# A change to a kernel

A Trainium2 kernel in Tile. Each change is traced through the code before it is run; then its result is given, and at the end why.

## The inputs

From the reference program:

~~~python
D_MODEL = 1024
BATCH = 1
SEQ = 1024
DEPTH = 1
CHUNK = 64
D_MIX = D_MODEL
LRU_WIDTH = D_MIX // 4
LRU_HEADS = 4
LRU_HEAD_DIM = LRU_WIDTH // LRU_HEADS
CONV_WIDTH = 4
LRU_C = 8.0
FOX_WIDTH = D_MIX // 2
FOX_HEAD_DIM = 64
FOX_HEADS = FOX_WIDTH // FOX_HEAD_DIM
Q_BLOCK = 128
RWKV_WIDTH = D_MIX - LRU_WIDTH - FOX_WIDTH
RWKV_HEAD_DIM = 64
RWKV_HEADS = RWKV_WIDTH // RWKV_HEAD_DIM
DECAY_RANK = 32
AAA_RANK = 32
GATE_RANK = 64
N_GROUPS = 4
EXPERTS_PER_GROUP = 4
N_EXPERTS = N_GROUPS * EXPERTS_PER_GROUP
TOP_K = 2
D_EXPERT = 256
NORM_EPS = 1e-6
GN_EPS = 64e-5
LRU_COLS = 2 * LRU_WIDTH
FOX_COLS = 3 * FOX_WIDTH + FOX_HEADS
RWKV_COLS = 3 * RWKV_WIDTH + DECAY_RANK + AAA_RANK + GATE_RANK
D_IN = LRU_COLS + FOX_COLS + RWKV_COLS
kernel_name = 'hybrid_rglru_fox_rwkv7_hiermoe'
~~~

The reference program's inputs, by name, type and shape:

~~~text
x: float32 [1, 1024, 1024]
norm1_g: float32 [1, 1024]
w_in: float32 [1, 1024, 2952]
conv_w: float32 [1, 4, 256]
conv_b: float32 [1, 256]
lru_wa: float32 [1, 4, 64, 64]
lru_ba: float32 [1, 256]
lru_wx: float32 [1, 4, 64, 64]
lru_bx: float32 [1, 256]
lru_lambda: float32 [1, 256]
lru_norm_g: float32 [1, 256]
fox_fb: float32 [1, 8]
fox_qnorm_g: float32 [1, 64]
fox_knorm_g: float32 [1, 64]
fox_norm_g: float32 [1, 512]
rwkv_mu: float32 [1, 896]
rwkv_w0: float32 [1, 256]
rwkv_w2: float32 [1, 32, 256]
rwkv_a0: float32 [1, 256]
rwkv_a2: float32 [1, 32, 256]
rwkv_g2: float32 [1, 64, 256]
rwkv_kk: float32 [1, 256]
rwkv_ka: float32 [1, 256]
rwkv_rk: float32 [1, 4, 64]
rwkv_ln_g: float32 [1, 256]
rwkv_ln_b: float32 [1, 256]
w_out: float32 [1, 1024, 1024]
norm2_g: float32 [1, 1024]
router_gw: float32 [1, 1024, 4]
router_gb: float32 [1, 4]
router_ew: float32 [1, 1024, 16]
router_eb: float32 [1, 16]
exp_w_gate: float32 [1, 16, 1024, 256]
exp_w_up: float32 [1, 16, 1024, 256]
exp_w_down: float32 [1, 16, 256, 1024]
~~~

## The kernel

This version passes the check below. Parts that the changes do not touch are left out, as marked.

~~~python
import math
from contextlib import ExitStack
import numpy as np
import concourse.bass as bass
import concourse.tile as tile
from concourse import mybir
from concourse._compat import with_exitstack
F32 = mybir.dt.float32
F16 = mybir.dt.float16
BF16 = mybir.dt.bfloat16
I32 = mybir.dt.int32
AF = mybir.ActivationFunctionType
ALU = mybir.AluOpType
AX = mybir.AxisListType
PSUM = bass.MemoryType.PSUM
DRAM = bass.MemoryType.DRAM
IOA = bass.IndirectOffsetOnAxis
P = 128
S = 1024
D = 1024
NT = S // P
NK = D // P
CH = 64
NCH = S // CH
NE = 16
CAP = 192
EPS = 1e-6
GN_EPS = 64e-5
EXPW = math.exp(-0.5)
WS = 256.0
LS = 64.0
NQ = 7
W3 = 1.6
W2 = 1.0
FMC = (((7, 0),), ((7, 1),), ((6, 0),), ((6, 1), (0, 0)), ((5, 0),), ((5, 1), (1, 0)), ((4, 0),), ((4, 1), (2, 0)), ((3, 0),))
FMT = ((2,), (5,), (2, 5), (1, 4, 6), (1, 3, 5, 7), (0, 1, 3, 5, 6))
NPS = ((0, 0, 0),)
PBO = 2
FSM = False
WC = 0.75
WT = (31.0, 28.0)
FX = (11.0, 0.5, 1e9)
W0 = 2.0
W1 = 3.0
PSPL = True
PLO = True
HPO = 3000
NEW = 6
MTI = 2
SQV = (1, 3, 5, 7)
HFO = (0,)
MK = (4, 7)
WEX = {0: 0}
LOP = 0
NEST = 5
GOE = 2
PF = 3
GB = 2
OB = 2
TSC = {0: (4, 5), 1: (6, 7), 3: (8,), 4: (9, 10), 5: (11,), 7: (12,), 8: (13, 14), 9: (15,)}
OSC = 4.0
PSH = 12.0 * math.log(2.0)
PV = {}
_c = 0
for _n, _w in (("mu", 7), ("w0", 2), ("a0", 2), ("kk", 2), ("ka", 2), ("rk", 2), ("lng", 2), ("lnb", 2),
               ("cw", 8), ("cb", 2), ("ba", 2), ("bx", 2), ("lam", 2), ("lg", 2), ("fg", 4), ("g1", 8)):
    PV[_n] = _c
    _c += _w
NPV = _c
BR = {}
# ... lines 71 to 74 left out
NBR = _c
CF = {}
# ... lines 77 to 82 left out
NCF = _c
NC0 = CF["mq"][0]
@with_exitstack
def hybrid_layer(ctx: ExitStack, tc: tile.TileContext, d, out, dbg=None, stop=99):
    nc = tc.nc
    V, A, G, PE = nc.vector, nc.scalar, nc.gpsimd, nc.tensor
    cnt = [0]
    def T(pool, shape, dt, tag, bufs=None):
        cnt[0] += 1
        kw = {} if bufs is None else {"bufs": bufs}
        return pool.tile(shape, dt, tag=tag, name=f"{tag}_{cnt[0]}", **kw)
    def pool(name, side=None, bufs=1, **kw):
        return tc.tile_pool(name=name, bufs=bufs, side=side, reuse_waits="tile", **kw)
    def dump(name, ap):
        if dbg is not None and name in dbg:
            nc.sync.dma_start(dbg[name], ap)
    cms = {}
    def opn(name, side=None):
        cms[name] = pool(name, side)
        return cms[name].__enter__()
    def cls(*names):
        for n in names:
            cms.pop(n).__exit__(None, None, None)
    def opnp(name, side=None):
        cms[name] = tc.tile_pool(name=name, bufs=1, space=PSUM, reuse_waits="tile", side=side)
        return cms[name].__enter__()
    pc = ctx.enter_context(pool("pc"))
    py = opn("py")
    psA = opnp("psA", "right")
    psH = opnp("psH")
    pd = ctx.enter_context(tc.tile_pool(name="pd", bufs=1, space=DRAM))
    def PA():
        return T(psA, [P, 1024], F32, "pa", bufs=2)
    def PB():
        return T(fst["psB"], [P, 512], F32, "pb", bufs=4)
    cf = T(pc, [P, NC0], F32, "cf")
    nc.sync.dma_start(cf[:, 0:P], d["cf"][:, 0:P])
    xts = [None] * NT
    wsts = {}
    pw = opn("pw")
    ph = opn("ph")
    pa4 = opn("pa4")
    hT = [T(ph, [P, 2, NK, 512], F16, f"h{k}") for k in range(2)]
    px = opn("px", "right")
    def wload(src):
        st = T(pw, [P, NK, P], F32, "wst", bufs=3)
        nc.sync.dma_start(st, src)
        return st
    pv = T(pc, [P, NPV], F32, "pv")
    for t in range(NT):
        xts[t] = T(px, [P, D], F32, f"xt{t}")
        nc.sync.dma_start(xts[t], d["x"][t * P:(t + 1) * P, :])
        if t == 1:
            nc.sync.dma_start(pv, d["pv"])
        if t == 5:
            wsts[0] = wload(d["wt"][0])
    wsts[1] = wload(d["wt"][1])
    nc.sync.dma_start(cf[:, P:NC0], d["cf"][:, P:NC0])
    mqk = T(px, [P, 2 * P], F32, "mqk")
    nc.sync.dma_start(mqk, d["cf"][:, NC0:NC0 + 2 * P])
    def C(n):
        return cf[:, CF[n][0]:CF[n][1]]
    def vec(n, i=0):
        return pv[:, PV[n] + i:PV[n] + i + 1]
    ident = C("id")
    brow = T(pc, [P, NBR - 1024], F32, "brow")
    nc.sync.dma_start(brow, d["br"][:, 1024:NBR].partition_broadcast(P))
    def B(n):
        return brow[:, BR[n][0] - 1024:BR[n][1] - 1024]
    lrf = T(px, [P, 3, 256], F32, "lrf")
    nc.sync.dma_start(lrf, d["lrw"])
    lrw = T(pc, [P, 4, 256], F16, "lrw")
    A.activation(lrw[:, 0:3], lrf, AF.Copy, scale=WS)
    V.scalar_tensor_tensor(lrw[32:64, 0:2], lrf[32:64, 0:2], WS, lrw[32:64, 0:2], op0=ALU.mult, op1=ALU.subtract)
    V.scalar_tensor_tensor(lrw[64:128, 3], lrf[64:128, 2], WS, lrw[64:128, 2], op0=ALU.mult, op1=ALU.subtract)
    wab = T(pc, [P, 2, 128], F32, "wab")
    nc.sync.dma_start(wab, d["wab"])
# ... lines 160 to 173 left out
    G.memset(epsb[:, 0:1], EPS)
    G.memset(epsb[:, 1:2], EPS * WS * WS)
    G.memset(epsb[:, 2:3], GN_EPS)
    G.memset(epsb[:, 3:4], 0.0)
    A.activation(epsb[:, 3:4], epsb[:, 3:4], AF.Sqrt)
    omu = T(pc, [P, 7], F32, "omu")
    mu2 = T(pc, [P, 7], F32, "mu2")
    muv = pv[:, PV["mu"]:PV["mu"] + 7]
    V.tensor_scalar(omu, muv, -1.0 / WS, 1.0 / WS, op0=ALU.mult, op1=ALU.add)
    V.tensor_scalar(mu2, muv, 1.0 / WS, None, op0=ALU.mult)
    oka = T(pc, [P, 2], F32, "oka")
    V.tensor_scalar(oka, pv[:, PV["ka"]:PV["ka"] + 2], -1.0, 1.0, op0=ALU.mult, op1=ALU.add)
    yT = [None] * NK
    def split(src, hi, lo, scale=1.0, pool=False):
        if pool:
            G.tensor_scalar(src, src, scale, None, op0=ALU.mult)
            A.copy(hi, src)
            G.tensor_tensor(lo, src, hi, op=ALU.subtract)
        else:
            A.activation(hi, src, AF.Copy, scale=scale)
            V.scalar_tensor_tensor(lo, src, scale, hi, op0=ALU.mult, op1=ALU.subtract)
    def inv_sqrt(dst, src, scale, bias, tmp):
        A.activation(tmp, src, AF.Sqrt, scale=scale, bias=bias)
        V.reciprocal(dst, tmp)
    def softplus(dst, u, n, pl, pin=False):
        au = T(pl, [P, n], F32, "sp_a")
        V.tensor_scalar(au, u, -1.0, None, op0=ALU.mult)
        V.tensor_tensor(au, au, u, op=ALU.max)
        e = T(pl, [P, n], F32, "sp_e")
        ex_ = A.activation(e, au, AF.Exp, scale=-1.0)
        if pin:
            tc.keep_in_program_order(ex_)
        den = T(pl, [P, n], F32, "sp_d")
        V.tensor_scalar(den, e, 2.0, None, op0=ALU.add)
        V.reciprocal(den, den)
        z = T(pl, [P, n], F32, "sp_z")
        V.tensor_tensor(z, e, den, op=ALU.mult)
        z2 = T(pl, [P, n], F32, "sp_z2")
        V.tensor_tensor(z2, z, z, op=ALU.mult)
# ... lines 213 to 217 left out
        V.tensor_tensor(acc, acc, z, op=ALU.mult)
        V.tensor_scalar(den, u, 0.0, None, op0=ALU.max)
        V.tensor_tensor(dst, den, acc, op=ALU.add)
    ss = T(px, [P, NT], F32, "ss1")
    rs = T(px, [P, NT], F32, "rs1")
    for q in range(4):
        dgs = []
        for t in (2 * q, 2 * q + 1):
            xn = T(px, [P, D], F32, "xn", bufs=2)
            if t in SQV:
                V.scalar_tensor_tensor(xn, xts[t], 1.0, xts[t], op0=ALU.mult, op1=ALU.mult, accum_out=ss[:, t:t + 1])
            else:
                A.activation(xn, xts[t], AF.Square, accum_out=ss[:, t:t + 1])
            tm = T(px, [P, 1], F32, "rt", bufs=2)
# ... lines 232 to 235 left out
        for k2 in range(4):
# ... lines 237 to 240 left out
                    PE.matmul(ps[:, j * 256 + i * P:j * 256 + (i + 1) * P], xts[2 * q + i][:, k * P:(k + 1) * P], dgs[i],
                              start=True, stop=True)
            for j in range(2):
                k = 2 * k2 + j
                tl = slice((q % 2) * 256, (q % 2) * 256 + 256)
                A.activation(hT[q // 2][:, 0, k, tl], ps[:, j * 256:(j + 1) * 256], AF.Copy, scale=vec("g1", k))
                V.scalar_tensor_tensor(hT[q // 2][:, 1, k, tl], ps[:, j * 256:(j + 1) * 256], vec("g1", k),
                                       hT[q // 2][:, 0, k, tl], op0=ALU.mult, op1=ALU.subtract)
    cls("px", "psH")
    psR = opnp("psR")
    cws = T(pa4, [P, 8], F32, "cws")
    V.tensor_scalar(cws, pv[:, PV["cw"]:PV["cw"] + 8], 1.0 / WS, None, op0=ALU.mult)
    lu = T(pa4, [P, 2], F32, "lu")
    V.tensor_scalar(lu, pv[:, PV["lam"]:PV["lam"] + 2], -1.0, None, op0=ALU.mult)
    spl = T(pa4, [P, 2], F32, "spl")
    softplus(spl, lu, 2, pa4, True)
    p8 = T(pa4, [P, 2], F32, "p8")
    V.tensor_scalar(p8, spl, 8.0, None, op0=ALU.mult)
    m8 = T(pa4, [P, 2], F32, "m8")
    V.tensor_scalar(m8, spl, -8.0, None, op0=ALU.mult)
    def inproj_T(i, mids={}):
        st = wsts.pop(i) if i in wsts else wload(d["wt"][i])
        w = T(pw, [P, 2, NK, P], F16, "w16", bufs=2)
        split(st, w[:, 0], w[:, 1], WS)
        ps = PA()
        for hfs in ((0,), (1,)) if i in HFO else ((0, 1),):
            for k in range(NK):
                if k in mids:
                    yield from mids[k]()
                for wi, hi in ((0, 0), (0, 1), (1, 0)):
                    for hf in hfs:
                        PE.matmul(ps[:, hf * 512:(hf + 1) * 512], w[:, wi, k, :], hT[hf][:, hi, k, :],
                                  start=(k == 0 and wi == 0 and hi == 0), stop=(k == NK - 1 and wi == 1))
                        yield 0.213
        return ps
    def shifted(ps, i, dst):
        A.activation(dst, ps, AF.Copy, scale=omu[:, i:i + 1])
        V.scalar_tensor_tensor(dst[:, 1:], ps[:, 0:S - 1], mu2[:, i:i + 1], dst[:, 1:], op0=ALU.mult, op1=ALU.add)
    pr = opn("pr", "right")
    def RA():
        return T(psR, [P, 1024], F32, "ra", bufs=1)
    def RB():
        return T(psR, [P, 512], F32, "rb", bufs=2)
    def Q(shape=None, dt=F32, bufs=NQ):
        return T(pr, shape or [P, S], dt, "q4", bufs=bufs)
    kri = T(pr, [P, NCH, 3, CH], F32, "kri")
    G.tensor_copy(kri[0:64, :, 1, :], ident[0:64, 0:64].unsqueeze(1).to_broadcast([64, NCH, CH]))
    G.tensor_copy(kri[64:128, :, 2, :], ident[64:128, 64:128].unsqueeze(1).to_broadcast([64, NCH, CH]))
    zbd = [T(pr, [P, 2, CH], F32, f"zbd{i}") for i in range(2)]
    ls = T(pr, [P, 3, S], F16, "ls")
    def mm2(ps, lhsT, rhs_t, lo, hi):
        for hf in range(2):
            PE.matmul(ps[:, hf * 512:(hf + 1) * 512], lhsT, rhs_t[lo:hi, hf * 512:(hf + 1) * 512], start=True, stop=True)
    def c3(ap):
        return ap.rearrange("p (c t) -> p c t", c=NCH)
    def low_rank():
        ps = yield from inproj_T(0)
        lr = Q()
        shifted(ps, 0, lr)
        A.activation(lr[0:32], lr[0:32], AF.Tanh)
        A.activation(lr[64:128], lr[64:128], AF.Sigmoid)
        for j, (a, b, c) in enumerate(((0, 32, 64), (32, 64, 64), (64, 128, 0))):
            A.activation(ls[a:b, j], lr[a:b], AF.Copy, scale=LS)
            V.scalar_tensor_tensor(ls[c:c + b - a, j], lr[a:b], LS, ls[a:b, j], op0=ALU.mult, op1=ALU.subtract)
        V.tensor_copy(ls[32:64, 0], ls[0:32, 0])
        V.tensor_copy(ls[0:32, 1], ls[32:64, 1])
    def in_k(ct, res, mids={}):
        kt_ = T(pr, [P, S], F32, "kraw")
        ps = yield from inproj_T(1 + 3 * ct, mids)
        shifted(ps, 1 + 3 * ct, kt_)
        res[ct] = [kt_, None, None]
    def in_r(ct, res, mids={}):
        rt_ = T(pr, [P, S], F32, "rraw")
        ps = yield from inproj_T(2 + 3 * ct, mids)
        shifted(ps, 2 + 3 * ct, rt_)
        res[ct][1] = rt_
    def in_v(ct, res, mids={}):
        vt_ = T(pr, [P, CH + S], F32, "vt")
        G.memset(vt_[:, 0:CH], 0.0)
        ps = yield from inproj_T(3 + 3 * ct, mids)
        shifted(ps, 3 + 3 * ct, vt_[:, CH:])
        res[ct][2] = vt_
    def rwkv(ct, res):
        cs = slice(ct * P, (ct + 1) * P)
        kt_ = res[0]
        kk = Q()
        A.activation(kk, kt_, AF.Copy, scale=vec("kk", ct))
        sq = Q()
        A.activation(sq, kk, AF.Square)
# ... lines 330 to 336 left out
        rnb = sq
        A.copy(rnb.rearrange("p (a b) -> p a b", b=64), rn.unsqueeze(2).to_broadcast([P, 16, 64]))
        yield W0
        ps = RA()
        mm2(ps, lrw[0:96, 0, cs], ls[:, 0], 0, 96)
        sg = Q()
        A.activation(sg, ps, AF.Sigmoid, bias=vec("w0", ct), scale=1.0 / (LS * WS))
        cum = Q()
        V.tensor_tensor_scan(cum, smask.rearrange("p c t -> p (c t)"), sg, 0.0, op0=ALU.mult, op1=ALU.add)
        yield W2
        ps = RA()
        mm2(ps, lrw[0:96, 1, cs], ls[:, 1], 0, 96)
        at = Q()
        A.activation(at, ps, AF.Sigmoid, bias=vec("a0", ct), scale=1.0 / (LS * WS))
        gin = sg
        A.activation(gin, cum, AF.Exp, scale=-EXPW)
        gl = T(pr, [P, NCH], F32, "gl")
        G.tensor_copy(gl, c3(gin)[:, :, CH - 1])
        ginv = cum
        A.activation(ginv, cum, AF.Exp, scale=EXPW)
        yield 1.6
        ps = RA()
        for t in range(NT):
            PE.transpose(ps[:, t * P:(t + 1) * P], rnb[:, t * P:(t + 1) * P], ident)
        V.tensor_tensor(kk, kk, ps, op=ALU.mult)
# ... lines 362 to 365 left out
        V.tensor_tensor(kk, kk, at, op=ALU.mult)
        for i in range(2):
            V.tensor_tensor(bk[i][:, :, 0, :], c3(kk)[:, 8 * i:8 * i + 8], c3(ginv)[:, 8 * i:8 * i + 8], op=ALU.mult)
        A.activation(at, at, AF.Identity, scale=vec("ka", ct), bias=oka[:, ct:ct + 1])
        V.tensor_tensor(kt_, kt_, at, op=ALU.mult)
        for i in range(2):
# ... lines 372 to 412 left out
        ps = RA()
# ... lines 414 to 438 left out
        ps = RA()
# ... lines 440 to 443 left out
        ps = RA()
# ... lines 445 to 449 left out
        on = uv
# ... lines 451 to 455 left out
        def norm4(g):
            g4 = slice(4 * g, 4 * g + 4)
            V.tensor_reduce(st[:, 0, g4], og[:, g4], axis=AX.X, op=ALU.add)
            A.activation(st[:, 1, g4], st[:, 0, g4], AF.Copy, scale=-1.0 / CH)
            V.tensor_tensor(og[:, g4], og[:, g4], st[:, 1, g4].unsqueeze(2).to_broadcast([P, 4, CH]), op=ALU.add)
            A.activation(osq, og[:, g4], AF.Square)
            V.tensor_reduce(st[:, 0, g4], osq, axis=AX.X, op=ALU.add)
            inv_sqrt(st[:, 2, g4], st[:, 0, g4], 1.0 / CH, epsb[:, 2:3], st[:, 1, g4])
            o8 = slice(4 * (g % 2), 4 * (g % 2) + 4)
            G.memset(on[g // 2][0:64, o8, 0], 0.0)
            G.memset(on[g // 2][64:128, o8, 1], 0.0)
            for h in range(2):
                os_ = slice(64 - 64 * h, 128 - 64 * h)
                V.tensor_tensor(on[g // 2][os_, o8, h, :], og[os_, g4], st[os_, 2, g4].unsqueeze(2).to_broadcast([64, 4, CH]),
                                op=ALU.mult)
        def out4(g):
            for c in range(4 * g, 4 * g + 4):
                PE.matmul(yps[:, c * CH:(c + 1) * CH], on[c // 8][:, c % 8].rearrange("p h v -> p (h v)"), C("si"),
                          start=True, stop=True)
        yield 1.5
        for c in range(NCH):
# ... lines 477 to 501 left out
            for h in range(2):
                os_ = slice(64 - 64 * h, 128 - 64 * h)
                A.copy(og[os_, c, :], p3[os_, h * CH:(h + 1) * CH])
            if c % 4 == 3:
                norm4(c // 4)
            if c % 4 == 2 and c > 4:
                out4(c // 4 - 1)
        gps = [RB(), RB()]
        yield 6.0
        out4(3)
        yr = Q()
        for i in range(2):
            hs_ = slice(512 * i, 512 * i + 512)
            A.activation(yr[:, hs_], yps[:, hs_], AF.Identity, scale=vec("lng", ct), bias=vec("lnb", ct))
        V.tensor_tensor(yr, yr, bv, op=ALU.add)
        y = T(py, [P, 2, S], F16, f"y{6 + ct}")
        for i in range(2):
            hs_ = slice(512 * i, 512 * i + 512)
            PE.matmul(gps[i], lrw[:, 2, cs], ls[:, 2, hs_], start=True, stop=False)
            PE.matmul(gps[i], lrw[64:128, 3, cs], ls[64:128, 2, hs_], start=False, stop=True)
            V.scalar_tensor_tensor(yr[:, hs_], gps[i], 1.0 / (LS * WS), yr[:, hs_], op0=ALU.mult, op1=ALU.mult)
        yT[6 + ct] = y
        split(yr, y[:, 0], y[:, 1])
    NL = 6
    def L():
        return T(pa4, [P, S], F32, "a4", bufs=NL)
    xcs, gis, rs_, ges, hss = {}, {}, {}, {}, {}
    def lru_x(ct):
        ps = yield from inproj_T(7 + ct)
        raw = rs_[ct] = L()
        A.copy(raw, ps)
        xc = xcs[ct] = L()
        A.activation(xc, raw, AF.Identity, scale=cws[:, 6 + ct:7 + ct], bias=vec("cb", ct))
        for j in range(3):
            sh = 3 - j
            V.scalar_tensor_tensor(xc[:, sh:], raw[:, 0:S - sh], cws[:, 2 * j + ct:2 * j + ct + 1], xc[:, sh:],
                                   op0=ALU.mult, op1=ALU.add)
    def gate_a(ct):
        ps = PA()
        mm2(ps, wab[:, ct], xcs[ct], 0, P)
        A.activation(rs_[ct], ps, AF.Sigmoid, bias=vec("ba", ct))
        yield 1.7
    def gate_b(ct):
        ps = PA()
        mm2(ps, wxb[:, ct], xcs[ct], 0, P)
        gi = gis[ct] = L()
        A.activation(gi, ps, AF.Sigmoid, bias=vec("bx", ct))
        lru_scan(ct)
        yield 1.7
    def lru_scan(ct):
        xc, r, gi = xcs[ct], rs_[ct], gis[ct]
        V.tensor_tensor(gi, gi, xc, op=ALU.mult)
        tau = xc
        A.activation(tau, r, AF.Tanh, scale=p8[:, ct:ct + 1])
        A.activation(r, r, AF.Exp, scale=m8[:, ct:ct + 1])
        a2 = L()
        A.activation(a2, r, AF.Square)
        V.scalar_tensor_tensor(tau, a2, 1.0, tau, op0=ALU.add, op1=ALU.mult)
        A.activation(tau, tau, AF.Sqrt)
        V.tensor_tensor(gi, gi, tau, op=ALU.mult)
        hss[ct] = a2
        V.tensor_tensor_scan(a2, r, gi, 0.0, op0=ALU.mult, op1=ALU.add)
    def lru_out(ct):
        ps = yield from inproj_T(9 + ct)
        r = rs_[ct]
        A.activation(r, ps, AF.Gelu_apprx_tanh, scale=1.0 / WS)
        V.tensor_tensor(hss[ct], hss[ct], r, op=ALU.mult)
    lrs = T(pa4, [P, NT], F32, "lrs")
    ltm = T(pa4, [P, NT], F32, "ltm")
    lst = {}
    def lru_norm():
        sqs = []
        for ct in range(2):
            sq = L()
            A.activation(sq, hss[ct], AF.Square)
            sqs.append(sq)
        G.tensor_tensor(sqs[0], sqs[0], sqs[1], op=ALU.add)
        yield 0.01
        lst["sqs"] = sqs
    def lru_norm1():
        sqs = lst["sqs"]
        pn = PB()
        for t in range(NT):
            PE.matmul(pn[:, t:t + 1], sqs[0][:, t * P:(t + 1) * P], C("ones")[:, 0:1], start=True, stop=True)
        inv_sqrt(lrs, pn[:, 0:NT], 1.0 / 256, epsb[:, 0:1], ltm)
        rb = sqs[0]
        A.copy(rb.rearrange("p (t c) -> p t c", t=NT), lrs.unsqueeze(2).to_broadcast([P, NT, P]))
        yield 2.0
    def lru_norm2():
        rb = lst["sqs"][0]
        for hf in range(2):
            ps = PB()
            for t in range(4):
                PE.transpose(ps[:, t * P:(t + 1) * P], rb[:, (4 * hf + t) * P:(4 * hf + t + 1) * P], ident)
            for ct in range(2):
                V.tensor_tensor(hss[ct][:, hf * 512:(hf + 1) * 512], hss[ct][:, hf * 512:(hf + 1) * 512], ps, op=ALU.mult)
        for ct in range(2):
            y = T(py, [P, 2, S], F16, f"y{ct}")
            yT[ct] = y
            A.activation(y[:, 0], hss[ct], AF.Copy, scale=vec("lg", ct))
            V.scalar_tensor_tensor(y[:, 1], hss[ct], vec("lg", ct), y[:, 0], op0=ALU.mult, op1=ALU.subtract)
        yield 0.9
    qd = T(pd, [S, 8, P], F16, "qd")
# ... lines 605 to 609 left out
    V.tensor_scalar(gqk, gqk, 0.125, None, op0=ALU.mult)
    bia = T(pc, [P, NT, 8], F32, "bia")
    def attn_proj(which, hh, mids={}):
        w = T(pw, [P, 2, NK, 256], F16, "w16", bufs=2)
        for i in range(2):
            st = wload(d["wq"][3 * hh + which][:, :, i * P:(i + 1) * P])
            split(st, w[:, 0, :, i * P:(i + 1) * P], w[:, 1, :, i * P:(i + 1) * P], WS, PSPL and (which, hh, i) not in NPS)
        for tq in range(4):
            ps = PB()
            for ti in range(2):
                t = 2 * tq + ti
                if t in mids:
                    yield from mids[t]()
                for k in range(NK):
                    for hi, wi in ((0, 0), (0, 1), (1, 0)):
                        PE.matmul(ps[:, ti * 256:(ti + 1) * 256], hT[t // 4][:, hi, k, (t % 4) * P:(t % 4) * P + P],
                                  w[:, wi, k], start=(k == 0 and hi == 0 and wi == 0), stop=(k == NK - 1 and hi == 1))
                        yield 0.107
            p3 = ps.rearrange("p (n v) -> p n v", v=64)
            ns = slice(8 * (tq % 2), 8 * (tq % 2) + 8)
            rows = slice(512 * (tq // 2), 512 * (tq // 2) + 512)
            if which == 2:
                if tq % 2 == 0:
                    v1 = T(pa4, [P, 16, 129], F16, "a4", bufs=NL)
                    G.memset(v1[:, :, 64:65], 1.0)
                A.activation(v1[:, ns, 0:64], p3, AF.Copy, scale=1.0 / WS)
                V.scalar_tensor_tensor(v1[:, ns, 65:129], p3, 1.0 / WS, v1[:, ns, 0:64], op0=ALU.mult, op1=ALU.subtract)
                if tq % 2:
                    nc.sync.dma_start(vd[rows, 4 * hh:4 * hh + 4].rearrange("(t p) h c -> p t (h c)", p=P),
                                      v1.rearrange("p (t h) c -> p t (h c)", t=4))
                continue
            if tq % 2 == 0:
                sq = L()
                s3 = sq.rearrange("p (n v) -> p n v", v=64)
                dst = T(pa4, [P, 16, 2, 64], F16, "a4", bufs=NL)
            A.activation(s3[:, ns].rearrange("p n v -> p (n v)"), ps, AF.Square)
            qss = T(pa4, [P, 3, 8], F32, "qss", bufs=2)
            V.tensor_reduce(qss[:, 0], s3[:, ns], axis=AX.X, op=ALU.add)
            inv_sqrt(qss[:, 2], qss[:, 0], 1.0 / 64, epsb[:, 1:2], qss[:, 1])
# ... lines 649 to 661 left out
    fst = {}
    def forget1():
# ... lines 664 to 668 left out
        for t in range(NT):
            for k in range(NK):
                for hi, wi in ((0, 0), (0, 1), (1, 0)):
                    PE.matmul(pf_[:, t * 8:t * 8 + 8], hT[t // 4][:, hi, k, (t % 4) * P:(t % 4) * P + P], wf16[:, wi, k],
                              start=(k == 0 and hi == 0 and wi == 0), stop=(k == NK - 1 and hi == 1))
        u = T(pa4, [P, 64], F32, "fu")
        V.scalar_tensor_tensor(u.rearrange("p (t h) -> p t h", h=8), pf_[:, 0:64].rearrange("p (t h) -> p t h", h=8),
                               -1.0 / WS, B("fb").unsqueeze(1).to_broadcast([P, NT, 8]), op0=ALU.mult, op1=ALU.subtract)
        spf = T(pa4, [P, 64], F32, "spf")
        softplus(spf, u, 64, pa4)
        fst["spf"] = spf
        yield 4.0
    def forget2():
        spf = fst["spf"]
        ps = PB()
        PE.matmul(ps[:, 0:64], C("ones"), spf, start=True, stop=True)
        PE.matmul(ps[:, 64:128], C("tri"), spf, start=True, stop=True)
        ex = T(pa4, [P, 64], F32, "ex")
        G.memset(ex[:, 0:8], 0.0)
        for t in range(1, NT):
            V.tensor_tensor(ex[:, 8 * t:8 * t + 8], ex[:, 8 * t - 8:8 * t], ps[:, 8 * t - 8:8 * t], op=ALU.add)
        ncq = T(pa4, [P, NT, 8], F32, "ncq")
        V.tensor_tensor(ncq.rearrange("p t h -> p (t h)"), ps[:, 64:128], ex, op=ALU.add)
        V.tensor_scalar(bia, ncq, PSH, None, op0=ALU.add)
        cst = T(pa4, [P, NT, 8, 2], F16, "cst")
        V.tensor_scalar(cst[:, :, :, 0], ncq, 1.0 / 64, None, op0=ALU.mult)
        V.scalar_tensor_tensor(cst[:, :, :, 1], ncq, 1.0 / 64, cst[:, :, :, 0], op0=ALU.mult, op1=ALU.subtract)
        fst["cst"] = cst
        yield 0.2
    def forget3():
        cst = fst["cst"]
        pst = PB().bitcast(F16)[:, 0:S]
        for t in range(NT):
            PE.transpose(pst[0:16, t * P:(t + 1) * P], cst[:, t].rearrange("p h r -> p (h r)"), id16)
        crow = T(pa4, [16, S], F16, "crow")
        V.tensor_copy(crow, pst[0:16, :])
        nc.sync.dma_start(crd, crow)
        yield 0.5
    ins, nxt = {}, {}
    wo = [None] * 4
    def wload_o(i):
        w = wo[i] = T(pw, [P, 2, 2, D], F16, "w16", bufs=2)
        for j in range(2):
            st = T(pw, [P, D], F32, "wst", bufs=3)
            nc.sync.dma_start(st, d["wo"][i][:, j])
            split(st, w[:, 0, j], w[:, 1, j], WS)
    mxs = {}
    def fload0():
        qk = fst["qk"] = T(pa4, [P, 2, S], F16, "a4", bufs=NL)
        mxs[0] = T(pa4, [P, 2, NT], F32, "mx0")
        nc.sync.dma_start(qk[:, 0], qd[:, 0, :], transpose=True)
        nc.sync.dma_start(qk[:, 1], kd.rearrange("s h c -> s (h c)")[:, 64:192], transpose=True)
        nc.sync.dma_start(qk[64:68, 0], d["qr"][0])
        nc.sync.dma_start(qk[64:66, 1], crd[0:2, :])
        nc.sync.dma_start(qk[66:68, 1], d["qr"][1, 2:4])
        yield 0.01
    def fmax0(*cs):
        q0, k0 = fst["qk"][:, 0], fst["qk"][:, 1]
        ps, o = PB(), 0
        for qt, i in cs:
            s0, s1 = 512 * i, min((qt + 1) * P, 512 * i + 512)
            n = s1 - s0
            dg = s1 == (qt + 1) * P
            PE.matmul(ps[:, o:o + n], q0[0:68, qt * P:(qt + 1) * P], k0[0:68, s0:s1], start=True, stop=not dg)
            if dg:
                PE.matmul(ps[:, o + n - P:o + n], idb, mqb, start=False, stop=True)
            V.tensor_reduce(mxs[0][:, i, qt:qt + 1], ps[:, o:o + n], axis=AX.X, op=ALU.max)
            o += n
        yield 0.213 * o / 512
    def wo_first():
        wload_o(0)
        yield 0.01
    def dense():
        yield from low_rank()
        yield from in_k(0, ins)
        yield from in_r(0, ins)
        yield from in_v(0, ins)
        yield from lru_x(0)
        yield from lru_x(1)
        ga = [{MK[0]: lambda c=c: gate_a(c), MK[1]: lambda c=c: gate_b(c)} for c in range(2)]
        yield from in_k(1, nxt, ga[0])
        yield from in_r(1, nxt, ga[1])
        yield from lru_out(0)
        yield from lru_out(1)
        yield from in_v(1, nxt)
        ins[1] = nxt[1]
        yield from lru_norm()
        cls("psA")
        fst["psB"] = opnp("psB", "right")
        for _ in range(PBO):
            PB()
        fm = [lambda c=c: fmax0(*c) for c in FMC]
        seq = [lru_norm1, lru_norm2, forget1, forget2, forget3, fload0] + fm + [wo_first]
        i = 0
        for j, (a, b) in enumerate(((0, 0), (1, 0), (2, 0), (0, 1), (1, 1), (2, 1))):
            m = {}
            for t in FMT[j]:
                m[t] = seq[i]
                i += 1
            yield from attn_proj(a, b, m)
        fst["post"] = seq[i:]
        wload_o(3)
    with tc.manual_schedule(engines={mybir.EngineType.PE}):
        dn = dense()
        def dfill(t):
            while t > 0:
                c = next(dn, None)
                if c is None:
                    return
                t -= c
        for ct in range(2):
            while ct not in ins:
                dfill(0.1)
            rw = rwkv(ct, ins[ct])
            dfill(W1)
            while True:
# ... lines 785 to 788 left out
                dfill(w)
    cls("psR", "pr")
    pf = opn("pf", "right")
    psF = opnp("psF")
    def FB(tag, dt=F32, bufs=1):
        t = T(psF if tag in ("s", "ob") else psM, [P, 512], F32, tag, bufs=bufs)
        return t if dt == F32 else t.bitcast(dt)
    KPL = (0, 2, 4, 6, 8, 10)
    KHV = (3, 7)
    KHP = ()
    MAXO = (0, 1, 2, 3, 4, 5, 6, 7)
    MXO, SHA, SHB, PRI = -2, 7, 9, 2
    LAG, FST = 3, 1
    FIL = (2, 2, 2, 2, 2, 2, 2, 2, 2, 2, 2, 2)
    NSB, NM, NO, NOP = 2, 2, 2, 2
    ops_, obs, pvs = {}, {}, {}
    def vload(i, j):
        nc.sync.dma_start(vst[i][j].rearrange("p t h c -> p t (h c)"),
                            vd[512 * i:512 * i + 512, 4 * j:4 * j + 4].rearrange("(t p) h c -> p t (h c)", p=P))
    def fox_pre(h, first=False):
        q3, k1, k2, ql, kh = (T(pf, [P, S], F16, n, bufs=b) for n, b in (("q3", 3), ("k1", 3), ("k2", 2), ("ql", 2), ("kh", 3)))
        sm = nc.scalar if first and FSM else nc.sync
        nc.sync.dma_start(q3, qd[:, h, :], transpose=True)
        nc.sync.dma_start(kh, kd[:, h, :], transpose=True)
# ... lines 813 to 824 left out
    def fox_max(h, qt, tag="m", nb=NM):
        q3, k1 = ops_[h][0:2]
        n = (qt + 1) * P
        for i, s0 in enumerate(range(0, n, 512)):
            s1 = min(n, s0 + 512)
            sp = FB(tag, bufs=nb)[:, 0:s1 - s0]
            PE.matmul(sp, q3[0:68, qt * P:(qt + 1) * P], k1[0:68, s0:s1], start=True, stop=(s1 < n))
            if s1 == n:
                PE.matmul(sp[:, s1 - s0 - P:s1 - s0], idb, mqb, start=False, stop=True)
            V.tensor_reduce(mxs[h][:, i, qt:qt + 1], sp, axis=AX.X, op=ALU.max)
    def fox_shift(h, tag="m", nb=NM):
        mx = mxs[h][:, 0]
        V.tensor_tensor(mx[:, 4:8], mx[:, 4:8], mxs[h][:, 1, 4:8], op=ALU.max)
        mst = T(pf, [P, NT, 4], F16, "mst", bufs=2)
        G.memset(mst[:, :, 0:2], 64.0)
        V.tensor_scalar(mst[:, :, 2], mx, -1.0 / 64, None, op0=ALU.mult)
        V.scalar_tensor_tensor(mst[:, :, 3], mx, -1.0 / 64, mst[:, :, 2], op0=ALU.mult, op1=ALU.subtract)
        yield
        ps = FB(tag, F16, bufs=nb)
        for t in range(NT):
            PE.transpose(ps[64:68, t * P:(t + 1) * P], mst[:, t], id16)
        A.copy(ops_[h][0][64:68, :], ps[64:68, :])
    SEGS = [(0, kt) for kt in range(4)] + [(1, kt) for kt in range(NT)]
    def fox_av(h, seg):
        i, kt = SEGS[seg]
        q3, _, k2, ql, kh = ops_[h]
# ... lines 851 to 859 left out
        pfx = T(pf, [P, 512], F32, "pfx", bufs=5)[:, 0:n]
        A.activation(pfx, sp, AF.Exp, bias=bia[:, kt, h:h + 1])
        pth = T(pf, [P, 512], F16, "pth", bufs=6)[:, 0:n]
        ptl = T(pf, [P, 512], F16, "ptl", bufs=6)[:, 0:n]
# ... lines 864 to 866 left out
        elif seg in KHP:
            G.tensor_scalar(pth, pfx, 1.0, 1.0, op0=ALU.mult, op1=ALU.mult)
        else:
            A.activation(pth, sp, AF.Exp, bias=bia[:, kt, h:h + 1])
        (G if seg in KPL else V).tensor_tensor(ptl, pfx, pth, op=ALU.subtract)
    def fox_pv(h, seg):
        i, kt = SEGS[seg]
# ... lines 874 to 880 left out
        for qt in range(s0 // P, s1 // P):
            j = qt % 4
            qs = slice(qt * P - s0, (qt + 1) * P - s0)
            PE.matmul(ob[:, j * 65:j * 65 + 65], pth[:, qs], vv, start=(kt == 0 and j == 0), stop=False,
                      skip_group_check=True)
# ... lines 886 to 906 left out
    def partial():
        for t in range(NT):
            qs = slice(t * P, (t + 1) * P)
            if t >= 4:
                i, j = 1 + (t - 4) // 2, t % 2
                st = T(po, [P, D], F32, "xp", bufs=2)
                nc.sync.dma_start(st, d["wo"][i][:, j])
                split(st, wo[i][:, 0, j], wo[i][:, 1, j], WS)
            xp = T(po, [P, D], F32, "xp", bufs=2)
            nc.sync.dma_start(xp, d["x"][qs, :])
            for hf in range(2):
                ps = FB("op", bufs=NOP)
                cs = slice(hf * 512, hf * 512 + 512)
                for k in (0, 1, 6, 7):
                    for yi, wi in ((0, 0), (0, 1), (1, 0)):
                        PE.matmul(ps, yT[k][:, yi, qs], wo[k // 2][:, wi, k % 2, cs],
                                  start=(k == 0 and yi == 0 and wi == 0), stop=(k == 7 and yi == 1))
                        yield
                V.scalar_tensor_tensor(xp[:, cs], ps, 1.0 / WS, xp[:, cs], op0=ALU.mult, op1=ALU.add)
            nc.sync.dma_start(xpd[qs, :], xp)
    with tc.manual_schedule(engines={mybir.EngineType.PE}):
        fox_pre(1)
        vload(0, 0)
        vload(1, 0)
        dfill(FX[0])
        for _ in fox_shift(0, "s", NSB):
            dfill(FX[1])
        dfill(FX[2])
    cls("psB", "pa4", "ph")
    po = opn("po")
    for i in (1, 2):
        wo[i] = T(po, [P, 2, 2, D], F16, f"wo{i}")
    for c in range(4):
        yT[2 + c] = T(po, [P, 2, S], F16, f"yf{c}")
    psM = opnp("psM", "right")
    def rnorm(tq, h):
        if h < 7:
            return
        ts = slice(4 * tq, 4 * tq + 4)
        V.tensor_reduce(orr[:, 0, ts], oss[:, ts], axis=AX.X, op=ALU.add)
        inv_sqrt(orr[:, 2, ts], orr[:, 0, ts], 1.0 / 512, epsb[:, 0:1], orr[:, 1, ts])
        V.tensor_scalar(orr[:, 2, ts], orr[:, 2, ts], 1.0 / (WS * OSC), None, op0=ALU.mult)
    def otrans(c, tq):
        ps = FB("op", bufs=NOP)
        for ti in range(4):
            PE.transpose(ps[:, ti * P:(ti + 1) * P], oal[tq][:, ti, c * P:(c + 1) * P], ident)
        qs = slice(tq * 512, (tq + 1) * 512)
        A.activation(yT[2 + c][:, 0, qs], ps, AF.Copy, scale=fg4[:, c:c + 1])
        V.scalar_tensor_tensor(yT[2 + c][:, 1, qs], ps, fg4[:, c:c + 1], yT[2 + c][:, 0, qs], op0=ALU.mult, op1=ALU.subtract)
    TRS = {}
    for c in range(4):
        TRS[2 * c + 1, 7] = (c, 0)
        if c < 3:
            TRS[2 * c + 2, 4] = (c, 1)
    with tc.manual_schedule(engines={mybir.EngineType.PE}):
# ... lines 962 to 964 left out
        def at(u, f):
            sched.setdefault(max(u, 0), []).append(f)
        for h in range(1, 8):
            b = 12 * (h - 1)
            for qt in range(NT):
                at(b + MXO + qt + (0 if h > 1 else -MXO), lambda h=h, qt=qt: fox_max(h, qt))
            at(b + SHA, lambda h=h: sh.update({h: fox_shift(h)}) or next(sh[h], None))
            at(b + SHB, lambda h=h: next(sh[h], None))
# ... lines 973 to 993 left out
        for _ in fill:
            pass
        rnorm(1, 7)
        otrans(3, 1)
    cls("psM", "psF", "pf")
    psA = opnp("psA")
    psO = opnp("psO")
    def PO(tag, dt=F32, bufs=2):
        t = T(psO, [P, 512], F32, tag, bufs=bufs)
        return t if dt == F32 else t.bitcast(dt)
    pk = opn("pk", "right")
    pe = opn("pe", "right")
    pt = opn("pt")
    wx = {}
    def wexp(e, pool_=False):
        r = wx.setdefault(e, [])
        for i in range(len(r), 3):
            st = T(pe, [P, 2048], F32, "est", bufs=NEST)
            src = d["wgu"][e, i].rearrange("p k c -> p (k c)") if i < 2 else d["wdn"][e].rearrange("p k c -> p (k c)")
            nc.sync.dma_start(st, src)
            w = T(pe, [P, 2, 2048], F16, "e16", bufs=NEW)
            sc = WS if e < GOE else go
            A.activation(w[:, 0], st, AF.Copy, scale=sc)
            V.scalar_tensor_tensor(w[:, 1], st, sc, w[:, 0], op0=ALU.mult, op1=ALU.subtract)
            r.append(w)
# ... lines 1019 to 1022 left out
    wr16 = T(pt, [P, 2, NK, 20], F16, "wr16")
    split(wrs, wr16[:, 0], wr16[:, 1], WS)
    sio = T(pt, [P, 384], F32, "sio")
    nc.scalar.dma_start(sio, d["cf"][:, CF["stri"][0]:CF["iota"][1]])
    stri16 = T(pt, [P, P], F16, "stri16")
    V.tensor_copy(stri16, sio[:, 0:P])
    one16 = T(pt, [P, P], F16, "one16")
    V.tensor_copy(one16, C("ones"))
    zt = T(po, [P, D], F32, "xp", bufs=2)
    G.memset(zt, 0.0)
    nc.sync.dma_start(out[S:S + P, :], zt)
    nc.sync.dma_start(out[S + P:S + CAP, :], zt[0:CAP - P])
    td = T(pd, [S, 2 * D], F16, "td")
    lg = T(pt, [P, NT, 20], F32, "lg")
    tmask = T(pt, [P, NE, NT], F32, "tmask")
    G.memset(tmask, 1.0)
    G.memset(tmask[:, :, 0:1], 0.0)
    iota16 = T(pk, [P, 256], F16, "iota16")
    G.tensor_copy(iota16, sio[:, P:384])
    go = T(pk, [P, 1], F32, "go")
    info = T(pk, [P, NE, NT, 5], F16, "info")
    G.tensor_copy(info[:, :, :, 0], C("tokid").unsqueeze(1).to_broadcast([P, NE, NT]))
    G.memset(info[:, :, :, 4], 1.0)
    s2 = T(pt, [P, 4, NT], F32, "s2")
    for t in range(NT):
        qs = slice(t * P, (t + 1) * P)
        if t in WEX:
            wexp(WEX[t])
        ps = PA()
        order = (2, 3, 4, 5)
        HF = [slice(0, 512), slice(512, 1024)]
        for hf in range(2):
            for k in order:
                for yi, wi in ((0, 0), (0, 1), (1, 0)):
                    PE.matmul(ps[:, HF[hf]], yT[k][:, yi, qs], wo[k // 2][:, wi, k % 2, HF[hf]],
                              start=(k == order[0] and yi == 0 and wi == 0), stop=(k == order[-1] and yi == 1))
        xr = T(py, [P, D], F32, f"y{(0, 1, 6, 7)[t % 4]}")
        nc.sync.dma_start(xr, xpd[qs, :])
        x1 = xr
        tf = T(pw, [P, D], F32, "wst", bufs=3)
        for hf in range(2):
            V.scalar_tensor_tensor(x1[:, HF[hf]], ps[:, HF[hf]], orr[:, 2, t:t + 1], xr[:, HF[hf]], op0=ALU.mult,
                                   op1=ALU.add)
            A.activation(tf[:, HF[hf]], x1[:, HF[hf]], AF.Square, accum_out=s2[:, hf, t:t + 1])
            if hf == 0:
                V.tensor_scalar(s2[:, 2, t:t + 1], s2[:, 0, t:t + 1], 1.0 / D, EPS, op0=ALU.mult, op1=ALU.add)
        nc.sync.dma_start(out[qs, :], x1)
        inv_sqrt(s2[:, 3, t:t + 1], s2[:, 1, t:t + 1], 1.0 / D, s2[:, 2, t:t + 1], s2[:, 0, t:t + 1])
        tw = T(pw, [P, 2, 2, D], F16, "w16", bufs=2)
        t16 = tw[:, 0]
        tT = tw[:, 1].rearrange("p a (k c) -> p a k c", k=NK)
        for hf in range(2):
            V.scalar_tensor_tensor(tf[:, HF[hf]], x1[:, HF[hf]], s2[:, 3, t:t + 1], g2b[:, HF[hf]], op0=ALU.mult, op1=ALU.mult)
            A.copy(t16[:, 0, HF[hf]], tf[:, HF[hf]])
            (G if t < LOP else V).tensor_tensor(t16[:, 1, HF[hf]], tf[:, HF[hf]], t16[:, 0, HF[hf]], op=ALU.subtract)
            for i in range(2):
                pq = PO("tr", F16)
                for k in range(4 * hf, 4 * hf + 4):
                    PE.transpose(pq[:, (k % 4) * P:(k % 4 + 1) * P], t16[:, i, k * P:(k + 1) * P], id16)
                dst = tT[:, i, 4 * hf:4 * hf + 4].rearrange("p k c -> p (k c)")
                if i == 0:
                    A.copy(dst, pq[:, 0:512])
                else:
                    V.tensor_copy(dst, pq[:, 0:512])
        nc.sync.dma_start(td[qs, :], t16.rearrange("p a b -> p (a b)"))
        ps = PO("lg")
        for k in range(NK):
            for hi, wi in ((0, 0), (0, 1), (1, 0)):
                PE.matmul(ps[:, 0:20], tT[:, hi, k], wr16[:, wi, k], start=(k == 0 and hi == 0 and wi == 0),
                          stop=(k == NK - 1 and hi == 1))
        V.scalar_tensor_tensor(lg[:, t], ps[:, 0:20], 1.0 / WS, brow[:, BR["gb"][0] - 1024:BR["eb"][1] - 1024],
                               op0=ALU.mult, op1=ALU.add)
    dump("lg", lg)
    def R(*shape):
        cnt[0] += 1
        return pt.tile([P] + list(shape), F32, tag=f"r{cnt[0]}", name=f"r{cnt[0]}")
    def bc(ap, *sh):
        return ap.unsqueeze(len(sh)).to_broadcast([P] + list(sh))
    def first_max(vals, *sh):
        d4 = C("d4").unsqueeze(1)
# ... lines 1103 to 1105 left out
        V.tensor_reduce(m, vals, axis=AX.X, op=ALU.max)
# ... lines 1107 to 1110 left out
        V.tensor_reduce(em, eq, axis=AX.X, op=ALU.max)
# ... lines 1112 to 1121 left out
    def tge(ap):
        return ap.rearrange("p (g e) t -> p t g e", e=4)
    oe = R(NT, 4, 4)
    V.tensor_tensor(oe, o1, o2, op=ALU.add)
    sel4 = bc(sel, NT, 4, 4)
    V.tensor_tensor(tge(M16), oe, sel4, op=ALU.mult)
    Mf = M16.rearrange("p e t -> p (e t)")
    ps = PO("lg")
# ... lines 1130 to 1133 left out
    ps = PO("lg")
# ... lines 1135 to 1137 left out
    V.tensor_tensor(posm, posm, M16, op=ALU.mult)
    V.tensor_scalar(go, posm[:, 0, 0:1], 0.0, WS, op0=ALU.mult, op1=ALU.add)
    gx = R(NT, 4)
    V.tensor_tensor(gx, gl_, bc(gm, NT, 4), op=ALU.subtract)
    A.activation(gx, gx, AF.Exp)
    gp = R(NT)
    V.tensor_reduce(gp, gx, axis=AX.X, op=ALU.add)
    V.tensor_scalar(gp, gp, 1.0 / 4096.0, None, op0=ALU.mult)
    dd = R(NT, 4)
    V.tensor_tensor(dd, m2, m1, op=ALU.subtract)
    A.activation(dd, dd, AF.Exp)
    w1 = R(NT, 4)
    V.scalar_tensor_tensor(w1, dd, 1.0, bc(gp, NT, 4), op0=ALU.add, op1=ALU.mult)
    V.reciprocal(w1, w1)
    V.tensor_tensor(w1, w1, sel, op=ALU.mult)
    w2 = R(NT, 4)
    V.tensor_tensor(w2, w1, dd, op=ALU.mult)
    V.tensor_tensor(o1, o1, bc(w1, NT, 4, 4), op=ALU.mult)
    V.tensor_tensor(o2, o2, bc(w2, NT, 4, 4), op=ALU.mult)
    W = R(NE, NT)
    V.tensor_tensor(tge(W), o1, o2, op=ALU.add)
# ... lines 1159 to 1167 left out
    V.tensor_reduce(nr, rds, axis=AX.X, op=ALU.add)
# ... lines 1169 to 1173 left out
    def PM(tag, n=512, dt=F32, bufs=1):
        t = T(psM, [P, n], F32, tag, bufs=bufs)
        return t if dt == F32 else t.bitcast(dt)
    pm = opn("pm")
    out2 = out.rearrange("r (h c) -> (r h) c", h=2)
    def onehot(e):
        oh = T(pm, [P, NT, 256], F16, "oh", bufs=OB)
        for t in range(NT):
            V.tensor_scalar(oh[:, t], iota16, posm[:, e, t:t + 1], None, op0=ALU.is_equal)
        return oh
    def table_mm(e, j, oh, ps):
        for b in range(2):
            for t in range(NT):
                PE.matmul(ps[:, (2 * j + b) * 5:(2 * j + b) * 5 + 5], oh[:, t, b * P:(b + 1) * P], info[:, e, t],
                          start=(t == 0), stop=(t == NT - 1))
# ... lines 1189 to 1197 left out
        gi = T(pm, [P, 8], I32, "gi", bufs=3)
# ... lines 1199 to 1209 left out
    def gather(e, j, tab):
        gi = tab[1]
        g1 = T(pm, [P, 2 * D], F16, "g1", bufs=GB)
        G.indirect_dma_start(g1, None, td, IOA(ap=gi[:, 2 * j:2 * j + 1], axis=0), bounds_check=S - 1)
        g2 = T(pm, [64, 2 * D], F16, "g2", bufs=GB)
        G.indirect_dma_start(g2, None, td, IOA(ap=gi[0:64, 2 * j + 1:2 * j + 2], axis=0), bounds_check=S - 1)
        return g1, g2
# ... lines 1217 to 1236 left out
        def hidden(c):
            A.activation(sg[:, c], pg[0][:, c], AF.Silu, scale=1.0 / WS)
            V.scalar_tensor_tensor(sg[:, c], pg[1][:, c], 1.0 / WS, sg[:, c], op0=ALU.mult, op1=ALU.mult)
            A.copy(hdf[:, 0, c], sg[:, c])
            V.tensor_tensor(hdf[:, 1, c], sg[:, c], hdf[:, 0, c], op=ALU.subtract)
# ... lines 1242 to 1256 left out
        ww, gi, si = tab
# ... lines 1258 to 1273 left out
        A.activation(ya, pa_, AF.Copy, scale=ww[:, 2 * j:2 * j + 1])
# ... lines 1275 to 1280 left out
    TABS = ((0, 1), (1, 3), (4, 4), (8, 4), (12, 4))
# ... lines 1282 to 1285 left out
            def oh_(x):
                if x < NE and x not in ohs:
                    ohs[x] = onehot(x)
            def tm_(x):
                if x >= NE:
                    return
                e0, j, n = grp[x]
                if j == 0:
                    pss[e0] = PM("tb")
                table_mm(x, j, ohs[x], pss[e0])
                if j == n - 1:
                    tb = table(pss[e0], n)
                    for i in range(n):
                        tabs[e0 + i] = (i, tb)
            def gath(e):
                if e < NE:
                    gs[e] = gather(e, *tabs[e])
            def newtg():
                return T(pm, [P, 2, NK, CAP], F16, "tg", bufs=2)
# ... lines 1305 to 1342 left out
    def put(n, a):
        c[:, CF[n][0]:CF[n][1]] = a
# ... lines 1345 to 1371 left out
def _pack(inp):
# ... lines 1373 to 1377 left out
    for ct in range(2):
# ... lines 1379 to 1382 left out
    def kp(m):
        return m.reshape(NK, P, -1).transpose(1, 0, 2)
# ... lines 1385 to 1394 left out
    def put(n, v):
        v = v.reshape(-1, P).T
        pv[:, PV[n]:PV[n] + v.shape[1]] = v
# ... lines 1398 to 1408 left out
    for j, (k, n) in enumerate((("rwkv_w2", 3), ("rwkv_a2", 3), ("rwkv_g2", 2))):
        lrw[0:n * a[k][0].shape[0], j] = np.tile(a[k][0], (n, 1))
    o["lrw"] = lrw
    def bd(m):
        r = np.zeros((P, 2, P), np.float32)
        for h in range(4):
            q = 64 * (h % 2)
            r[q:q + 64, h // 2, q:q + 64] = m[h]
        return r
# ... lines 1418 to 1426 left out
_OUT = ((S + CAP, D), "float32")
def kernel(**inputs):
# ... lines 1429 to 1432 left out
    for name, a in _pack(inputs).items():
        arrays[f"in_{name}_dram"] = a
        d[name] = nc.dram_tensor(f"in_{name}_dram", a.shape, mybir.dt.from_np(a.dtype), kind="ExternalInput").ap()
    out = nc.dram_tensor("out_0_dram", _OUT[0], mybir.dt.from_np(np.dtype(_OUT[1])), kind="ExternalOutput").ap()
# ... lines 1437 to 1441 left out
~~~

## The check

Each version is built for the chip and then run in the instruction-level simulator with its race detector on. The run must end, and the outputs must be finite and agree with the reference within bounds. A version can fail by a data race, a semaphore race, a deadlock, NaN or inf, wrong values, a read of memory that it has not written, or a refusal by the build. The simulator fills memory that was never written with NaN and refuses most reads of bytes that still belong to an earlier tile. Tile gives a tile its slot at its first write; tiles of one tag take their slots in the order in which the code first writes them, while other ready work may be reordered; a deadlock over slots is found when the kernel is built. The race detector takes semaphore waits and drains, with what follows from them, as order. Queue order serves between TensorE's matmuls and transposes, except in the row-tile case below; on another engine it does not order a compute instruction's write after an earlier compute instruction's read, whatever the distance. It also counts as data races, when nothing orders them, two engines on one PSUM bank and 32-partition quadrant, reads included; two matmuls from different row tiles of one tiling mode into one bank and quadrant; and two Pool instructions in which different Q7 cores both read or both write the same 16 partitions, the cores being counted from each operand's start partition. A wait on an engine's compute instruction covers its earlier compute instructions. Most reads of SBUF or PSUM bytes last written under another tensor's name are refused, padding included.

## Change 1, to the kernel above

~~~diff
--- before.py
+++ after.py
@@ -33,9 +33,8 @@
 W3 = 1.6
 W2 = 1.0
 FMC = (((7, 0),), ((7, 1),), ((6, 0),), ((6, 1), (0, 0)), ((5, 0),), ((5, 1), (1, 0)), ((4, 0),), ((4, 1), (2, 0)), ((3, 0),))
-FMT = ((2,), (5,), (2, 5), (1, 4, 6), (1, 3, 5, 7), (0, 1, 3, 5, 6))
-NPS = ((0, 0, 0),)
-PBO = 2
+FMT = ((2,), (5,), (0, 5), (0, 2, 7), (1, 3, 5, 7), (0, 1, 3, 5, 6))
+NPS = ()
 FSM = False
 WC = 0.75
 WT = (31.0, 28.0)
@@ -111,10 +110,13 @@
     psA = opnp("psA", "right")
     psH = opnp("psH")
     pd = ctx.enter_context(tc.tile_pool(name="pd", bufs=1, space=DRAM))
-    def PA():
-        return T(psA, [P, 1024], F32, "pa", bufs=2)
+    pbn = [0]
     def PB():
-        return T(fst["psB"], [P, 512], F32, "pb", bufs=4)
+        pbn[0] += 1
+        return T(psA, [P, 512], F32, f"pb{pbn[0] % 4}")
+    def PB2():
+        return [PB(), PB()]
+    HS = (slice(0, 512), slice(512, 1024))
     cf = T(pc, [P, NC0], F32, "cf")
     nc.sync.dma_start(cf[:, 0:P], d["cf"][:, 0:P])
     xts = [None] * NT
@@ -262,20 +264,22 @@
         st = wsts.pop(i) if i in wsts else wload(d["wt"][i])
         w = T(pw, [P, 2, NK, P], F16, "w16", bufs=2)
         split(st, w[:, 0], w[:, 1], WS)
-        ps = PA()
+        ps = PB2()
         for hfs in ((0,), (1,)) if i in HFO else ((0, 1),):
             for k in range(NK):
                 if k in mids:
                     yield from mids[k]()
                 for wi, hi in ((0, 0), (0, 1), (1, 0)):
                     for hf in hfs:
-                        PE.matmul(ps[:, hf * 512:(hf + 1) * 512], w[:, wi, k, :], hT[hf][:, hi, k, :],
+                        PE.matmul(ps[hf], w[:, wi, k, :], hT[hf][:, hi, k, :],
                                   start=(k == 0 and wi == 0 and hi == 0), stop=(k == NK - 1 and wi == 1))
                         yield 0.213
         return ps
     def shifted(ps, i, dst):
-        A.activation(dst, ps, AF.Copy, scale=omu[:, i:i + 1])
-        V.scalar_tensor_tensor(dst[:, 1:], ps[:, 0:S - 1], mu2[:, i:i + 1], dst[:, 1:], op0=ALU.mult, op1=ALU.add)
+        for hf in range(2):
+            A.activation(dst[:, HS[hf]], ps[hf], AF.Copy, scale=omu[:, i:i + 1])
+        for lo, hi, src in ((1, 512, ps[0][:, 0:511]), (512, 513, ps[0][:, 511:512]), (513, S, ps[1][:, 0:511])):
+            V.scalar_tensor_tensor(dst[:, lo:hi], src, mu2[:, i:i + 1], dst[:, lo:hi], op0=ALU.mult, op1=ALU.add)
     pr = opn("pr", "right")
     def RA():
         return T(psR, [P, 1024], F32, "ra", bufs=1)
@@ -290,7 +294,7 @@
     ls = T(pr, [P, 3, S], F16, "ls")
     def mm2(ps, lhsT, rhs_t, lo, hi):
         for hf in range(2):
-            PE.matmul(ps[:, hf * 512:(hf + 1) * 512], lhsT, rhs_t[lo:hi, hf * 512:(hf + 1) * 512], start=True, stop=True)
+            PE.matmul(ps[hf] if isinstance(ps, list) else ps[:, HS[hf]], lhsT, rhs_t[lo:hi, HS[hf]], start=True, stop=True)
     def c3(ap):
         return ap.rearrange("p (c t) -> p c t", c=NCH)
     def low_rank():
@@ -529,7 +533,8 @@
     def lru_x(ct):
         ps = yield from inproj_T(7 + ct)
         raw = rs_[ct] = L()
-        A.copy(raw, ps)
+        for hf in range(2):
+            A.copy(raw[:, HS[hf]], ps[hf])
         xc = xcs[ct] = L()
         A.activation(xc, raw, AF.Identity, scale=cws[:, 6 + ct:7 + ct], bias=vec("cb", ct))
         for j in range(3):
@@ -537,15 +542,17 @@
             V.scalar_tensor_tensor(xc[:, sh:], raw[:, 0:S - sh], cws[:, 2 * j + ct:2 * j + ct + 1], xc[:, sh:],
                                    op0=ALU.mult, op1=ALU.add)
     def gate_a(ct):
-        ps = PA()
+        ps = PB2()
         mm2(ps, wab[:, ct], xcs[ct], 0, P)
-        A.activation(rs_[ct], ps, AF.Sigmoid, bias=vec("ba", ct))
+        for hf in range(2):
+            A.activation(rs_[ct][:, HS[hf]], ps[hf], AF.Sigmoid, bias=vec("ba", ct))
         yield 1.7
     def gate_b(ct):
-        ps = PA()
+        ps = PB2()
         mm2(ps, wxb[:, ct], xcs[ct], 0, P)
         gi = gis[ct] = L()
-        A.activation(gi, ps, AF.Sigmoid, bias=vec("bx", ct))
+        for hf in range(2):
+            A.activation(gi[:, HS[hf]], ps[hf], AF.Sigmoid, bias=vec("bx", ct))
         lru_scan(ct)
         yield 1.7
     def lru_scan(ct):
@@ -564,7 +571,8 @@
     def lru_out(ct):
         ps = yield from inproj_T(9 + ct)
         r = rs_[ct]
-        A.activation(r, ps, AF.Gelu_apprx_tanh, scale=1.0 / WS)
+        for hf in range(2):
+            A.activation(r[:, HS[hf]], ps[hf], AF.Gelu_apprx_tanh, scale=1.0 / WS)
         V.tensor_tensor(hss[ct], hss[ct], r, op=ALU.mult)
     lrs = T(pa4, [P, NT], F32, "lrs")
     ltm = T(pa4, [P, NT], F32, "ltm")
@@ -753,10 +761,6 @@
         yield from in_v(1, nxt)
         ins[1] = nxt[1]
         yield from lru_norm()
-        cls("psA")
-        fst["psB"] = opnp("psB", "right")
-        for _ in range(PBO):
-            PB()
         fm = [lambda c=c: fmax0(*c) for c in FMC]
         seq = [lru_norm1, lru_norm2, forget1, forget2, forget3, fload0] + fm + [wo_first]
         i = 0
@@ -932,7 +936,7 @@
         for _ in fox_shift(0, "s", NSB):
             dfill(FX[1])
         dfill(FX[2])
-    cls("psB", "pa4", "ph")
+    cls("psA", "pa4", "ph")
     po = opn("po")
     for i in (1, 2):
         wo[i] = T(po, [P, 2, 2, D], F16, f"wo{i}")
@@ -1048,7 +1052,7 @@
         qs = slice(t * P, (t + 1) * P)
         if t in WEX:
             wexp(WEX[t])
-        ps = PA()
+        ps = T(psA, [P, 1024], F32, "pa", bufs=2)
         order = (2, 3, 4, 5)
         HF = [slice(0, 512), slice(512, 1024)]
         for hf in range(2):
~~~

### Trace

**Step 1. Hunks in order.**
- Constants: `FMT` entries 2 and 3 become `(0, 5)` and `(0, 2, 7)`; `NPS = ()`; `PBO` is gone.
- `PA()` is removed. `PB()` now takes `[P, 512]` F32 from `psA` with tag `f"pb{pbn[0] % 4}"` and no `bufs`; `PB2()` and `HS` are new.
- `inproj_T`: `ps = PB2()`, one tile per half.
- `shifted`: two activations and three `scalar_tensor_tensor` calls over pieces.
- `mm2`: accepts a list.
- `lru_x`, `gate_a`, `gate_b`, `lru_out`: evacuation per half.
- `dense`: `cls("psA")`, the opening of `psB` and the two dummy `PB()` calls are removed.
- `cls("psB", ...)` becomes `cls("psA", ...)`.
- Tail: `ps = T(psA, [P, 1024], F32, "pa", bufs=2)`.

**Step 2. `FMT` and the mids.** `seq` holds 6 + 9 + 1 = 16 entries. The new `FMT` gives 1+1+2+3+4+5 = 16, as before. `forget1` runs at projection 2, t=0, `forget2` at t=5; `forget3` at projection 3, t=0, `fload0` at t=2, and the first `fmax0` at t=7. `fload0` reads `crd`, written by `forget3` just before it in code order. It also reads the head-0 parts of `qd` and `kd`, which come from projections 0 and 1. The order of producers is kept.

**Step 3. `NPS = ()`.** Projection (0, 0, 0) now takes the Pool branch: `G.tensor_scalar(src, src, ...)`, `A.copy(hi, src)`, `G.tensor_tensor(lo, src, hi)`. All operands are SBUF tiles `wst` and `w16`, so Pool may touch them. The other `attn_proj` loads use the same branch with the same shapes, and each of the three instructions depends on its predecessor through a tile. This closes.

**Step 4. PSUM totals.** Formerly `pa` took 2 slots of 4096 B, which is 4 banks; `psB` later took 4 x 2048 B, again 4 banks. Now `pb0` to `pb3` take one bank each, 4 banks. `psH`, then `psR` (`ra` 2 banks, `rb` 2 banks), stand on the other side as before. No growth.

**Step 5. `shifted` by index.** Piece 1: dst 1..511 from `ps[0]` 0..510, 511 elements. Piece 2: dst 512 from `ps[0]` 511. Piece 3: dst 513..1023 from `ps[1]` 0..510, 511 elements. Each column c receives input column c-1, as before. Column 0 has only the activation. Each `scalar_tensor_tensor` has one PSUM tensor input. Values are kept.

**Step 6. Late name binding.** `PB` reads `psA` when called. `psA` is closed after `dfill(FX[2])`, whose 1e9 drains `dn`, and rebound later by `psA = opnp("psA")`. The tail's `T(psA, [P, 1024], F32, "pa", bufs=2)` then equals the old `PA()`. A surviving `PA()` in left-out lines cannot be checked.

**Step 7. Tag rotation by hand.** `T` passes no `bufs`, and `opnp` opens the pool with `bufs=1`, so each of the four tags has exactly one slot. The counter goes as follows in `dense`:
- `low_rank` (i=0): 1, 2 give pb1, pb2.
- `in_k(0)`: 3, 4 give pb3, pb0.
- `in_r(0)`: 5, 6 give pb1, pb2.
- `in_v(0)`: 7, 8 give pb3, pb0.
- `lru_x(0)`: 9, 10 give pb1, pb2.
- `lru_x(1)`: 11, 12 give pb3, pb0.
- `in_k(1, nxt, ga[0])`: 13, 14 give pb1, pb2.

Up to `lru_x(1)`, each pair is fully accumulated and evacuated with no other pair allocated in between. A reuse waits only on Scalar and Vector reads already traced. Those turns are safe.

**Step 8. The mids of `in_k(1)`.** Question: which tags do the gates get while the pair (pb1, pb2) still accumulates? `MK = (4, 7)`, and `ga[0]` maps 4 to `gate_a` and 7 to `gate_b`.
- k=0..3: matmuls into pb1 and pb2, so both slots are held from the first write.
- k=4: `yield from mids[k]()` runs `gate_a(0)`: counter 15, 16, tags pb3, pb0. The slots are free once `lru_x(1)` has been evacuated. Its sigmoids read them, then they are released.
- k=4..6: more matmuls into pb1, pb2.
- k=7: `if k in mids` comes before the matmuls of k=7. `gate_b(0)` calls `PB2()`: counter 17, 18, tags pb1, pb2.

The single slots of pb1 and pb2 are held by the in-projection's pair, whose last accesses are the k=7 matmuls and the activations in `shifted`, all later in the code.

**Step 9. Can anything break the wait?** The first write of the new pb1 tile is `PE.matmul(ps[hf] ...)` in `mm2`, inside `gate_b`. It needs the old pb1 tile's release, and a release depends on all accessors of the tile. Those include the k=7 matmuls with `stop=True`. The whole of `dense` is driven under `tc.manual_schedule(engines={mybir.EngineType.PE})`, so TensorE keeps the code's order and the k=7 matmuls cannot move ahead of `gate_b`'s. The gate matmul waits on the release, the release on the k=7 matmuls, and those on the gate matmul's place in the queue. That is a closed cycle.

**Step 10. Did the old form have it?** With `bufs=2` under one tag `pa`, the in-projection held one slot. `gate_a` took the other and released it after its sigmoid, and `gate_b` took that same one. The freed slot served because all tiles shared a tag. Here the freed slots are pb3 and pb0, but the rotation by count demands pb1 and pb2. The yields into `rwkv` call only `RA` and `RB`, so they do not shift the count.

**Step 11. Remaining places.** `in_r(1)` with `ga[1]` repeats the pattern: its pair is 19, 20 (pb3, pb0), and `gate_b(1)` takes 23, 24 (pb3, pb0). In `attn_proj`, the accumulating tile holds one tag, and a mid shown takes at most two (`lru_norm2`), so the rotation does not come back to it there. `forget1`'s allocation is partly left out.

**Step 12. Weighing.** Index arithmetic, bank totals and mid order all hold. The cycle at k=7 of `in_k(1)` rests on fixed tag numbers and fixed TensorE order, so it should arise on every schedule. The slot allocator is expected to find it during the build and report a deadlock, before any simulated data matters.

Verdict before the run: it deadlocks (chance of passing: 3 in 100).

### Result

The version deadlocked.

~~~text
DeadlockException: Deadlock detected!
Tile w16_203_1293 (needed by I-1294, InstActivation from kernel.py::195) is waiting for a slot of tag 'w16' of pool 'pw' (bufs=2); all of that tag's slots are held by w16_171_1033, w16_182_1116.
Tile wst_266_1720 (needed by I-1721, InstDMACopy from kernel.py::131) is waiting for a slot of tag 'wst' of pool 'pw' (bufs=3); all of that tag's slots are held by wst_202_1291, wst_222_1428, wst_243_1571.
Tile pb1_176_1086 (needed by I-1088, InstMatmult from kernel.py::297) is waiting for a slot of tag 'pb1' of pool 'psA' (bufs=1); all of that tag's slots are held by pb1_172_1036.
If the tiles on a line above must be live at the same time, raise bufs= for their tag or give some of them another tag.
  line 1441, in kernel: with tile.TileContext(nc) as tc:
~~~

## Trying a fix

Steps 8 and 9 found this: `pb1_172_1036` is the pair tile of `in_k(1)`, `pb1_176_1086` the `gate_b(0)` tile behind I-1088. The `w16` and `wst` lines likely follow from it. Both gates must reuse the pair that the projection does not hold; step 11's `gate_b(1)` is cured alike.

~~~diff
--- before.py
+++ after.py
@@ -544,4 +544,5 @@
     def gate_a(ct):
         ps = PB2()
+        pbn[0] -= 2
         mm2(ps, wab[:, ct], xcs[ct], 0, P)
         for hf in range(2):
@@ -550,4 +551,5 @@
     def gate_b(ct):
         ps = PB2()
+        pbn[0] -= 2
         mm2(ps, wxb[:, ct], xcs[ct], 0, P)
         gi = gis[ct] = L()
~~~

`gate_a(0)`, `gate_b(0)` and then `in_r(1)` take pb3 and pb0; `gate_a(1)`, `gate_b(1)` and `lru_out(0)` take pb1 and pb2. PSUM stays at four banks here. The risk is the fixed rotation: `lru_out(1)` waits for `rraw` and `lru_norm1` for `vt`, both single slots whose last uses in `rwkv(0)` are left out. These places come late in the fill, so a pass is more likely than not. Chance of passing: 76 in 100.

The patched version passed the check.

The pass confirms that the patch cures the fault for the check; the patched version was not run on a chip. The rotation, the one slot per tag and the four banks stay. Each `gate_b` now waits for the sigmoids of its `gate_a`, as in the kernel before the change. The patch was not tested apart from the change's other hunks. The waits on `rraw` and `vt`, whose last uses lie in left-out lines, closed no cycle here.

## Why change 1 failed

A tile needs a slot of its own tag at its first write, and a slot freed under another tag does not serve. The code sets this up: `PB()` rotates over four tags without `bufs`, and `opnp` opens `psA` with `bufs=1`. The message confirms it.

Before the change, one tag with two slots protected these lines: the projection kept one, and the gates used the other in turn. The rewind gives both gates the pair that the projection does not hold, which restores that turn.

On a chip. The build stops while the instructions are being ordered, so no program exists and nothing reaches a chip.

The trace in hindsight. The forecast of the trace was right. Step 8 decided it, with step 9 closing the cycle.

Step 8 has one false detail: the pair's "last accesses are the k=7 matmuls and the activations in `shifted`". The three `V.scalar_tensor_tensor` calls come after, two reading `ps[0]` and one `ps[1]`; the cycle stands regardless.

Step 10's claim that `rwkv` calls "only `RA` and `RB`" rested partly on left-out lines; the message's pb1 pair agrees with a count that was not shifted there. Step 11's repeat in `in_r(1)` recounts correctly but was not run without the rewind. Its `forget1` allocation stays partly unseen, yet the patched version keeps the rotation and was built without a deadlock.

To carry over. When a PSUM tag with several slots is replaced by tags rotated by a counter with one slot each, number every allocation, including those made by a callback in the middle of an accumulation, and check that none comes back to a tag whose tile still has accesses that must run after the new tile's first write, such as the rest of an accumulation under a fixed TensorE order.
